# A change to a kernel

A Trainium2 kernel in raw Bass for eight cores. Each change is traced through the code before it is run; then its result is given, and at the end why.

## The inputs

From the reference program:

~~~python
D_MODEL = 1024
BATCH = 8
SEQ = 2048
DEPTH = 1
DEC_BATCH = 128
DEC_SEQ = 8
PAST_LEN = 16384
POOL_WINDOWS = (2, 4, 8, 16)
N_POOL_GROUPS = len(POOL_WINDOWS)
POOL_GROUP = D_MODEL // 8
D_POOL = N_POOL_GROUPS * POOL_GROUP
POOL_BUF = max(POOL_WINDOWS) - 1
HEAD_DIM = 128
D_HGRN = D_MODEL
N_HEADS = D_HGRN // HEAD_DIM
CHUNK = 64
D_FF = ((8 * D_MODEL // 3 + 255) // 256) * 256
D_IN = D_POOL + 4 * D_HGRN + 2 * D_MODEL
ALPHA = (2.0 * DEPTH) ** 0.25
BETA = (8.0 * DEPTH) ** -0.25
LN_EPS = 1e-5
RMS_EPS = 1e-6
def setup_inputs(seed: int = 0) -> dict:
    key = jax.random.key(seed)
    ks = jax.random.split(key, 24)
    nrm = lambda k, shape, s: jax.random.normal(k, shape, jnp.float32) * s
    Dl = DEPTH
    return {
        "x_prompt": nrm(ks[0], (BATCH, SEQ, D_MODEL), 1.0),
        "x_sample": nrm(ks[1], (DEC_BATCH, DEC_SEQ, D_MODEL), 1.0),
        "state_pool": nrm(ks[2], (Dl, DEC_BATCH, POOL_BUF, D_POOL), 1.0),
        "state_hgrn": nrm(ks[3], (Dl, DEC_BATCH, N_HEADS, HEAD_DIM, HEAD_DIM), 0.5),
        "c_prompt": nrm(ks[4], (BATCH, D_MODEL), 1.0),
        "c_sample": nrm(ks[5], (DEC_BATCH, D_MODEL), 1.0),
        "w_ada": nrm(ks[6], (Dl, D_MODEL, 6 * D_MODEL), 0.5 * D_MODEL ** -0.5),
        "b_ada": nrm(ks[7], (Dl, 6 * D_MODEL), 0.01),
        "w_in": nrm(ks[8], (Dl, D_MODEL, D_IN), D_MODEL ** -0.5),
        "w_pool_grp": nrm(ks[9], (Dl, N_POOL_GROUPS, POOL_GROUP, POOL_GROUP), POOL_GROUP ** -0.5),
        "pool_scale": 1.0 + nrm(ks[10], (Dl, D_POOL), 0.1),
        "lb_logits": nrm(ks[11], (Dl + 1, D_HGRN), 0.1),
        "hgrn_norm_w": 1.0 + nrm(ks[12], (Dl, D_HGRN), 0.1),
        "w_a": nrm(ks[13], (Dl, D_POOL, D_MODEL), BETA * D_POOL ** -0.5),
        "w_b": nrm(ks[14], (Dl, D_HGRN, D_MODEL), BETA * D_HGRN ** -0.5),
        "w_out": nrm(ks[15], (Dl, D_MODEL, D_MODEL), BETA * D_MODEL ** -0.5),
        "ln1_g": 1.0 + nrm(ks[16], (Dl, D_MODEL), 0.1),
        "ln1_b": nrm(ks[17], (Dl, D_MODEL), 0.01),
        "w_gate": nrm(ks[18], (Dl, D_MODEL, D_FF), D_MODEL ** -0.5),
        "w_up": nrm(ks[19], (Dl, D_MODEL, D_FF), D_MODEL ** -0.5),
        "w_down": nrm(ks[20], (Dl, D_FF, D_MODEL), BETA * D_FF ** -0.5),
        "ln2_g": 1.0 + nrm(ks[21], (Dl, D_MODEL), 0.1),
        "ln2_b": nrm(ks[22], (Dl, D_MODEL), 0.01),
    }
~~~

## The kernel

This version passes the check below. Parts that the changes do not touch are left out, as marked.

~~~python
import numpy as np
from contextlib import ExitStack
import concourse.bass as bass
import concourse.mybir as mybir
from concourse.bass_utils import run_bass_kernel_spmd
F32 = mybir.dt.float32
BF16 = mybir.dt.bfloat16
I32 = mybir.dt.int32
AF = mybir.ActivationFunctionType
ALU = mybir.AluOpType
ALPHA = 2.0 ** 0.25
LN_EPS = 1e-5
EPS2 = LN_EPS / (ALPHA * ALPHA)
RMS_EPS = 1e-6
NCORE = 8
NT = 2176
NWB = 6
NSTG = 3
NCONS = 1104
TILES = [(0, 512), (512, 512), (1024, 512), (1536, 512), (2048, 128)]
def build_nc():
    nc = bass.Bass("TRN2", target_bir_lowering=False)
    din = lambda n, s: nc.dram_tensor(n, list(s), F32, kind="ExternalInput").ap()
    dout = lambda n, s: nc.dram_tensor(n, list(s), F32, kind="ExternalOutput").ap()
# ... lines 25 to 44 left out
    d_x1 = nc.dram_tensor("x1s", [128, 8, NT], F32, kind="Internal").ap()
    es = ExitStack()
    with es:
        ARENA_F = 53200
        arena = es.enter_context(nc.sbuf_tensor("arena", [128, ARENA_F], F32))
        apos = [0]
        def carve_at(off, nel, dt):
            nb = nel * (2 if dt == BF16 else 4)
            assert off % 4 == 0 and off + nb <= ARENA_F * 4, "arena overflow"
            a = arena[:, off // 4:(off + nb + 3) // 4]
            return a.bitcast(BF16)[:, :nel] if dt == BF16 else a
        def carve(nel, dt):
            off = apos[0]
            apos[0] += (nel * (2 if dt == BF16 else 4) + 63) // 64 * 64
            return carve_at(off, nel, dt)
        v3 = lambda a, n0: a.rearrange("p (a b) -> p a b", a=n0)
        s3 = lambda a: a.rearrange("p (a b) -> p a b", a=16)
        CONS = carve(NCONS, F32)
        SMALL = carve(64, F32)
        IDB = carve(128, BF16)
        ONESB = carve(128, BF16)
        SM4B = carve(4, BF16)
        CTF = v3(carve(8 * 17, F32), 8)
        SCT = v3(carve(8 * 17, BF16), 8)
        BADAT = carve(48, F32)
        MODT = v3(carve(48 * 17, F32), 48)
        CO = carve(56, F32)
        WPG = v3(carve(512, BF16), 4)
        Z32 = carve(128, F32)
        LNC = carve(64, F32)
        SPL = v3(carve(24, BF16), 3)
        wbf_off = apos[0]
        WBF = [carve(2048, BF16) for _ in range(NWB)]
        STG = [None] * NSTG
        for i in reversed(range(NSTG)):
            STG[i] = carve(2048, F32)
        ut_off = apos[0]
        UT = v3(carve(8 * NT, BF16), 8)
        HT = UT
        yhg_off = apos[0]
        YHG = v3(carve(8 * NT, BF16), 8)
# ... lines 86 to 89 left out
        VX = v3(carve(4 * 128, BF16), 4)
        FA = [carve(512, F32) for _ in range(2)]
        FF = [carve(514, F32) for _ in range(2)]
        PP = [carve(512, F32) for _ in range(2)]
        RR = carve(512, F32)
        RP = [carve(16, F32) for _ in range(2)]
        QS = [carve(512, F32) for _ in range(2)]
        SG = [carve(512, F32) for _ in range(3)]
        KT = [carve(512, BF16) for _ in range(2)]
        QD = [carve(512, BF16) for _ in range(3)]
        QX = carve(128, BF16)
        Q2 = [carve(512, BF16) for _ in range(2)]
        VT = [v3(carve(512, BF16), 4) for _ in range(3)]
        AM = [v3(carve(512, BF16), 4) for _ in range(2)]
        KTT = v3(carve(512, BF16), 4)
        OSQ = carve(512, BF16)
        SH = v3(carve(8 * 128, F32), 8)
        SBF = [v3(carve(8 * 128, BF16), 8) for _ in range(3)]
        NHP = [carve(128, F32) for _ in range(2)]
        RS = [carve(17, F32) for _ in range(2)]
        RY = carve(17, F32)
        RT = carve(17, F32)
        RH = carve(17, F32)
        RSB = [v3(carve(36, BF16), 2) for _ in range(2)]
        h_end = apos[0]
        XIN = [v3(carve_at(yhg_off + i * 16384, 4096, F32), 8) for i in range(2)]
        WPGS = carve_at(yhg_off, 512, F32)
        apos[0] = g_off
        YPOOL = v3(carve(4 * NT, BF16), 4)
        mrg_off = apos[0]
        MRG = v3(carve(8 * NT, BF16), 8)
        PA, PB = [carve_at(mrg_off + i * 8448, 2064, F32) for i in range(2)]
        m_off = apos[0]
        ZP = [carve(2064, F32) for _ in range(2)]
        MT = [carve(NT, BF16) for _ in range(2)]
        ZPS = [v3(carve(16 * 24, F32), 16) for _ in range(2)]
        PAS = v3(carve_at(mrg_off + 2 * 8448, 16 * 24, F32), 16)
        PBS = v3(carve_at(mrg_off + 2 * 8448 + 1536, 16 * 24, F32), 16)
        T16 = carve_at(mrg_off + 2 * 8448 + 3072, 16, F32)
        m_end = apos[0]
        apos[0] = m_off
        TA = [carve(512, F32) for _ in range(4)]
        TM = [carve(512, F32) for _ in range(2)]
        m_end = max(m_end, apos[0])
        x2_off = mrg_off + 34816
        XR = [v3(carve_at(yhg_off, 4096, F32), 8), v3(carve_at(yhg_off + 16384, 4096, F32), 8), v3(carve_at(g_off, 4096, F32), 8)]
        RBQ = [carve_at(x2_off + 12288 + i * 1024, 512, BF16) for i in range(8)]
        TS1 = carve_at(x2_off + 12288 + 8192, 1024, F32)
        apos[0] = yhg_off
        AT, at_off = [], []
        for (_, n) in TILES:
            at_off.append(apos[0])
            AT.append(v3(carve(22 * n, BF16), 22))
        TF = [carve(512, F32) for _ in range(4)]
        WD = [carve(1408, BF16) for _ in range(4)]
        f_end = apos[0]
        apos[0] = ut_off
        WD += [carve(1408, BF16) for _ in range(12)]
        XD = [carve_at(wbf_off, 4096, F32), carve_at(wbf_off + 16384, 4096, F32),
              carve_at(at_off[0], 4096, F32), carve_at(at_off[1], 4096, F32), carve_at(at_off[2], 1024, F32)]
        XD = [v3(a, 8) for a in XD]
        RBD = [TF[i // 2].bitcast(BF16)[:, (i % 2) * 512:(i % 2 + 1) * 512] for i in range(8)]
        assert max(h_end, m_end, f_end, x2_off + 12288 + 8192 + 4096) <= ARENA_F * 4, (h_end, m_end, f_end)
        IDN32 = CONS[:, 0:128]
        MASKP = CONS[:, 128:256]
        MASKS = CONS[:, 256:384]
        INVC = v3(CONS[:, 400:464], 4)
        E64, E8 = CONS[:, 464:976], CONS[:, 976:1104]
        PSC = SMALL[:, 0:4]
# ... lines 159 to 161 left out
        PS = [es.enter_context(nc.psum_tensor("PS%d" % i, [128, 512], F32)) for i in range(8)]
        mcol = lambda pk: MODT[:, pk, 0:1]
        mrow = lambda pk: MODT[:, pk, 1:17].unsqueeze(2).to_broadcast([128, 16, 8])
        mrow8 = lambda pk: MODT[:, pk:pk + 8, 1:17].unsqueeze(3).to_broadcast([128, 8, 16, 8])
        x8 = lambda a: a.rearrange("p k (a b) -> p k a b", a=16)
        units, UI = [], {}
        def unit(kind, i, src, nel):
            UI[(kind, i)] = len(units)
            units.append((src, nel))
# ... lines 171 to 188 left out
        NU = len(units)
# ... lines 190 to 199 left out
        wslot = lambda w: WBF[w % NWB] if w < wd0 else WD[w - wd0]
        HJ = [(h, t) for h in range(8) for t in range(5)]
        NJ = len(HJ)
# ... lines 203 to 218 left out
        RO, RI, RC = [], {}, []
        def ring(kind, i, sem, v):
            RI[(kind, i)] = len(RO)
            RO.append((kind, i))
            RC.append((sem, v))
        NRING = 3
# ... lines 225 to 240 left out
        freed = {}
# ... lines 242 to 250 left out
            freed[UI[("mb", j)]] = ("mg", 4 * 5 * (j + 1))
        for u in range(4):
            freed[UI[("wo", u)]] = ("out", 40)
        for u in range(22):
            freed[UI[("gu", u)]] = ("ff", 2 * 5 * (u + 1))
        names = ["cst", "sml", "ctl", "bad", "wpl", "setup", "sct", "wpgc", "co", "mod", "modt", "modx", "cast", "xi0", "xi1", "u", "us",
                 "pf", "pq", "pg", "pv", "ktt", "att", "kv", "po", "rs", "rb",
                 "th", "fa", "qs", "kc", "sg", "os", "vt", "sb", "s0b", "np",
# ... lines 259 to 264 left out
        s = {n: es.enter_context(nc.semaphore(n)) for n in names}
        LAGS = {0: (3, 6, 4, 7), 1: (1, 3, 2, 4)}
        def ln_steps(which, kind):
            lp, lb, ls, lq = LAGS[which]
            at = {}
            for ti in range(5):
                if kind == "pair":
                    for k in range(8):
                        at.setdefault(8 * ti + k + lp, []).append(("pair", ti, k))
                    at.setdefault(8 * ti + 7 + lb, []).append(("bcast", ti, 0))
                if kind == "dve":
                    at.setdefault(8 * ti + 7 + ls, []).append(("small", ti, 0))
                    for q in range(4):
                        at.setdefault(8 * ti + 7 + lq + q, []).append(("piece", ti, q))
                if kind == "act":
                    for k in range(8):
                        at.setdefault(8 * ti + k, []).append(("pair", ti, k))
                    for q in range(4):
                        at.setdefault(8 * ti + 8 + lq + q, []).append(("piece", ti, q))
            return at
        block = es.enter_context(nc.Block())
        @block.tensor
        def _(e):
            def unit_ready(w):
                e.wait_ge(s["cast"], w + 1)
            def rbank(kind, i):
                idx = RI[(kind, i)]
                if idx >= NRING:
                    sem, v = RC[idx - NRING]
                    e.wait_ge(s[sem], v)
                return PS[idx % NRING]
            def mm8(out, wv, col, act, c0, n, sem, kc=8):
                for k in range(kc):
                    i = e.matmul(out, lhsT=wv[:, k, col:col + 128], rhs=act[:, k, c0:c0 + n], start=k == 0, stop=k == kc - 1)
                i.then_inc(sem, 1)
            def mods(i):
                w = UI[("ada", i)]
                unit_ready(w)
                wv = v3(wslot(w), 8)
                bk = rbank("mod", i)
                for jj in range(2):
                    for k in range(8):
                        m = e.matmul(bk[:, jj * 17:(jj + 1) * 17], lhsT=wv[:, k, jj * 128:(jj + 1) * 128], rhs=SCT[:, k, :], start=k == 0, stop=k == 7)
                m.then_inc(s["mod"], 1)
# ... lines 309 to 368 left out
            def sums(i):
                nt = TILES[HJ[i][1]][1] // 128
                bk = rbank("rs", i)
                e.wait_ge(s["os"], i + 1)
                for ti in range(nt):
                    m = e.matmul(bk[:, ti:ti + 1], lhsT=OSQ[:, ti * 128:(ti + 1) * 128], rhs=ONESB[:, 0:1], start=True, stop=True)
                m.then_inc(s["rs"], 1)
            def spread(i):
                h, t = HJ[i]
                nt = TILES[t][1] // 128
                bk = rbank("rb", i)
                e.wait_ge(s["nv"], 15 * (h + 1))
                for ti in range(nt):
                    for q in range(2):
                        m = e.matmul(bk[:, ti * 128:(ti + 1) * 128], lhsT=RSB[h % 2][:, q, 4 * t + ti:4 * t + ti + 1].to_broadcast([128, 128]), rhs=IDB, start=q == 0, stop=q == 1)
                m.then_inc(s["rb"], 1)
# ... lines 385 to 425 left out
            def mix(g):
                for ti, (c0, n) in enumerate(TILES):
                    y = 5 * g + ti
                    e.wait_ge(s["mt"], y + 1)
                    if y >= 4:
                        e.wait_ge(s["ypa"], y - 3)
                    e.matmul(PS[4 + y % 4][:, :n], lhsT=WPG[:, g, :], rhs=MT[g % 2][:, c0:c0 + n], start=True, stop=True).then_inc(s["yp"], 1)
# ... lines 433 to 457 left out
            def ln_part(which, part):
                kind, ti, k = part
                c, nt = 5 * which + ti, TILES[ti][1] // 128
                if kind == "pair":
                    m = 8 * c + k
                    ring_ = RBD if which else RBQ
                    if k == 0 and c:
                        e.wait_ge(s["lnv"], c)
                    for z_ in range(2):
                        e.wait_ge(s["rbq"], 2 * m + 1 + z_)
                        for tt in range(nt):
                            i = e.matmul(PS[4 + z_][:, tt:tt + 1], lhsT=ring_[2 * (m % 4) + z_][:, tt * 128:(tt + 1) * 128], rhs=ONESB[:, 0:1], start=k == 0 and tt == 0, stop=k == 7 and tt == nt - 1)
                    i.then_inc(s["lns"], 1)
                else:
                    e.wait_ge(s["lnc"], c + 1)
                    if c:
                        e.wait_ge(s["lnx"], 4 * c)
                    for z_ in range(2):
                        for tt in range(nt):
                            for q in range(3):
                                i = e.matmul(PS[6 + z_][:, tt * 128:(tt + 1) * 128], lhsT=SPL[:, q, 4 * z_ + tt:4 * z_ + tt + 1].to_broadcast([128, 128]), rhs=IDB, start=q == 0, stop=q == 2)
                        i.then_inc(s["lnb"], 1)
            e.wait_ge(s["mrg"], 40)
            steps = ln_steps(0, "pair")
            for o in range(max(steps) + 1):
                if o < 40:
                    ti, j = o // 8, o % 8
                    c0, n = TILES[ti]
                    unit_ready(UI[("wo", 3)])
                    if o >= 4:
                        e.wait_ge(s["xo"], o - 3)
                    mm8(PS[o % 4][:, :n], v3(wslot(UI[("wo", j // 2)]), 8), (j % 2) * 128, MRG, c0, n, s["out"])
                for part in steps.get(o, []):
                    ln_part(0, part)
            e.wait_ge(s["ht"], 40)
            e.wait_ge(s["lnx"], 20)
            for f in range(110):
                u, (c0, n) = f // 5, TILES[f % 5]
                unit_ready(UI[("gu", u)])
                if f >= 4:
                    e.wait_ge(s["at"], f - 3)
                wv = wslot(UI[("gu", u)])
                b0 = 2 * (f % 4)
                mm8(PS[b0][:, :n], v3(wv[:, 0:1024], 8), 0, HT, c0, n, s["ff"])
                mm8(PS[b0 + 1][:, :n], v3(wv[:, 1024:2048], 8), 0, HT, c0, n, s["ff"])
            e.wait_ge(s["at"], 110)
            steps = ln_steps(1, "pair")
            for d in range(max(steps) + 1):
                if d < 40:
# ... lines 507 to 510 left out
                        e.wait_ge(s["xd"], d - 3)
                    for kc in range(22):
                        wv = v3(WD[2 * j + kc // 11], 11)
                        i = e.matmul(PS[d % 4][:, :n], lhsT=wv[:, kc % 11, :], rhs=AT[ti][:, kc, :], start=kc == 0, stop=kc == 21)
                    i.then_inc(s["dn"], 1)
                for part in steps.get(d, []):
                    ln_part(1, part)
        @block.scalar
        def _(e):
            done = [0]
            def cast_to(w1):
                while done[0] <= min(w1, NU - 1):
                    w = done[0]
                    done[0] += 1
                    nel = units[w][1]
                    e.wait_ge(s["stg%d" % stg_slot[w]], 16 * stg_cnt[w])
                    if NWB <= w < wd0:
                        sem, v = freed[w - NWB]
                        e.wait_ge(s[sem], v)
                    if w >= wd0 + 4:
                        e.wait_ge(s["ff"], 220)
                    e.activation(out=wslot(w)[:, :nel], in_=STG[stg_slot[w]][:, :nel], func=AF.Copy).then_inc(s["cast"], 1)
            def copy_kt(i):
                nt = TILES[HJ[i][1]][1] // 128
                pkb = PS[4][:].bitcast(BF16).rearrange("p (a b) -> p a b", a=8)
                e.wait_ge(s["ktt"], i + 1)
                if i:
                    e.wait_ge(s["kv"], KV0[i])
                e.activation(out=KTT[:, :nt, :], in_=pkb[:, :nt, :], func=AF.Copy).then_inc(s["kc"], 1)
            def squares(i):
                n = TILES[HJ[i][1]][1]
                e.wait_ge(s["po"], i + 1)
                if i:
                    e.wait_ge(s["rs"], i)
                e.activation(out=OSQ[:, :n], in_=PS[7][:, :n], func=AF.Square).then_inc(s["os"], 1)
            def state_copies(i):
                h, t = HJ[i]
                if t < 4:
                    for z_ in range(2):
                        e.wait_ge(s["st"], ST0[i] + 4 * z_ + 4)
                        if i >= 2:
                            e.wait_ge(s["po"], i - 1)
                        e.activation(out=SBF[NP[i] % 3][:, 4 * z_:4 * z_ + 4, :], in_=SH[:, 4 * z_:4 * z_ + 4, :], func=AF.Copy).then_inc(s["sb"], 1)
                    if t == 3:
                        if h >= 2:
                            e.wait_ge(s["nps"], 16 * (h - 1))
                        e.activation(out=NHP[h % 2], in_=SH[:, 7, :], func=AF.Identity, scale=C1[:, h:h + 1]).then_inc(s["np"], 1)
# ... lines 558 to 614 left out
            for g in range(4):
                for ti, (c0, n) in enumerate(TILES):
# ... lines 617 to 622 left out
                    else:
                        e.wait_ge(s["zsl"], 16 * (g + 1))
                        e.activation(out=ZPS[g % 2][:, :, 16:24], in_=s3(PS[q % 4][:, 0:128]), func=AF.Copy).then_inc(s["za"], 1)
                for gg in ([g - 1] if g else []) + ([3] if g == 3 else []):
                    for ti, (c0, n) in enumerate(TILES):
                        y = 5 * gg + ti
                        e.wait_ge(s["yp"], y + 1)
                        e.activation(out=YPOOL[:, gg, c0:c0 + n], in_=PS[4 + y % 4][:, :n], func=AF.Identity, scale=PSC[:, gg:gg + 1]).then_inc(s["ypa"], 1)
            e.wait_ge(s["mt"], 20)
            e.wait_ge(s["zpo"], 64)
            e.wait_ge(s["zso"], 64)
            e.wait_ge(s["yp"], 20)
            for m in range(40):
                j, (c0, n) = m // 5, TILES[m % 5]
                bk = 4 * (m % 2)
                for z_ in range(2):
                    e.wait_ge(s["mg"], 4 * m + 2 + 2 * z_)
                    if m >= 2:
                        e.wait_ge(s["tm"], 2 * (m - 2) + 1 + z_)
                    e.activation(out=TA[2 * (m % 2) + z_][:, :n], in_=PS[bk + 1 + 2 * z_][:, :n], func=AF.Tanh, scale=0.5).then_inc(s["ta"], 1)
                if m % 5 in (1, 3):
                    cast_to(UI[("ma" if m % 5 == 1 else "mb", j + 1)] if j < 7 else UI[("wo", 1 + 2 * (m % 5 == 3))])
            def ln_part(which, part):
                kind, ti, k = part
                c, n = 5 * which + ti, TILES[ti][1]
                X = XD[ti] if which else XR[ti % 3]
                if kind == "pair":
                    m = 8 * c + k
                    ring_ = RBD if which else RBQ
                    e.wait_ge(s["xd" if which else "xo"], 8 * ti + k + 1)
                    if m >= 4:
                        e.wait_ge(s["lns"], m - 3)
                    e.activation(out=ring_[2 * (m % 4)][:, :n], in_=X[:, k, :n], func=AF.Copy).then_inc(s["rbq"], 1)
                    e.activation(out=ring_[2 * (m % 4) + 1][:, :n], in_=X[:, k, :n], func=AF.Square).then_inc(s["rbq"], 1)
                    return
                e.wait_ge(s["lnx"], 4 * c + k + 1)
                for kk in (2 * k, 2 * k + 1):
                    if which:
                        e.activation(out=X[:, kk, :n], in_=X[:, kk, :n], func=AF.Identity, scale=LG2[:, kk:kk + 1], bias=LB2[:, kk:kk + 1]).then_inc(s["yl"], 1)
                    elif ti < 4:
                        e.activation(out=HT[:, kk, TILES[ti][0]:TILES[ti][0] + n], in_=X[:, kk, :n], func=AF.Identity, scale=GS[:, kk:kk + 1], bias=BS[:, kk:kk + 1]).then_inc(s["ht"], 1)
            e.wait_ge(s["mrg"], 40)
            e.wait_ge(s["mg"], 160)
            e.wait_ge(s["modx"], 6)
            steps = ln_steps(0, "act")
            for o in range(max(steps) + 1):
                for part in steps.get(o, []):
                    ln_part(0, part)
                if o in (2, 4):
                    cast_to(UI[("gu", o // 2 - 1)])
            cast_to(UI[("gu", 3)])
            for f in range(110):
                u, (c0, n) = f // 5, TILES[f % 5]
                if f % 5 == 2:
                    cast_to(UI[("gu", u + 4)] if u < 18 else UI[("wd", u - 18)])
                e.wait_ge(s["ff"], 2 * f + 1)
                if f >= 4:
                    e.wait_ge(s["at"], f - 3)
                e.activation(out=TF[f % 4][:, :n], in_=PS[2 * (f % 4)][:, :n], func=AF.Silu).then_inc(s["fs"], 1)
            e.wait_ge(s["at"], 110)
            steps = ln_steps(1, "act")
            for d in range(max(steps) + 1):
# ... lines 685 to 689 left out
        def _(e):
            TT = lambda out, in0, in1, op: e.tensor_tensor(out=out, in0=in0, in1=in1, op=op)
            STT = lambda out, in0, sc, in1, op0, op1: e.scalar_tensor_tensor(out=out, in0=in0, scalar=sc, in1=in1, op0=op0, op1=op1)
            def TS(out, in0, s1, s2, op0, op1=None):
                if op1 is None:
                    return e.tensor_scalar(out=out, in0=in0, scalar1=s1, scalar2=None, op0=op0)
                return e.tensor_scalar(out=out, in0=in0, scalar1=s1, scalar2=s2, op0=op0, op1=op1)
            nseq = [0]
            def seq(i):
                i.then_inc(s["dv"], 1)
                nseq[0] += 1
            def seq_wait():
                e.wait_ge(s["dv"], nseq[0])
            def mods(i):
                e.wait_ge(s["mod"], i + 1)
                TT(MODT[:, 2 * i:2 * i + 2, :], v3(PS[RI[("mod", i)] % NRING][:, 0:34], 2), BADAT[:, 2 * i:2 * i + 2].unsqueeze(2).to_broadcast([128, 2, 17]), ALU.add).then_inc(s["modt"], 1)
            def phase1(t):
                c0, n = TILES[t]
                X = XIN[t % 2]
# ... lines 709 to 713 left out
                else:
                    xs = X[:, :, 0:128]
                    seq(TT(x8(xs), x8(xs), mrow8(8), ALU.mult))
                    seq_wait()
                    TT(x8(UT[:, :, c0:c0 + n]), x8(xs), mrow8(0), ALU.add).then_inc(s["u"], 1)
            def mask(i):
                h, t = HJ[i]
                n = TILES[t][1]
                nt = n // 128
                e.wait_ge(s["att"], i + 1)
                if i >= 2:
                    e.wait_ge(s["po"], i - 1)
                MK = MASKS if t == 4 else MASKP
                TT(AM[i % 2][:, :nt, :], v3(PS[3][:, :n], nt), MK.unsqueeze(1).to_broadcast([128, nt, 128]), ALU.mult).then_inc(s["am"], 1)
            def decay(i):
                h, t = HJ[i]
                n = TILES[t][1]
                L, E = (8, E8) if t == 4 else (64, E64)
                nch = n // L
                F, P = FF[i % 2], PP[i % 2]
# ... lines 734 to 774 left out
            def gated(i):
                h, t = HJ[i]
                c0, n = TILES[t]
                e.wait_ge(s["os"], i + 1)
                e.wait_ge(s["sg"], i + 1)
                STT(T1[h % 2][:, c0:c0 + n], PS[7][:, :n], NW2[:, h:h + 1], SG[i % 3][:, :n], ALU.mult, ALU.mult).then_inc(s["t1"], 1)
            def row_sums(i):
                h, t = HJ[i]
                nt = TILES[t][1] // 128
                e.wait_ge(s["rs"], i + 1)
                TS(RS[h % 2][:, 4 * t:4 * t + nt], PS[RI[("rs", i)] % NRING][:, 0:nt], 128.0 * RMS_EPS, None, ALU.add).then_inc(s["rsc"], 1)
# ... lines 786 to 810 left out
            def normed(i):
                h, t = HJ[i]
                c0, n = TILES[t]
                e.wait_ge(s["rb"], i + 1)
                e.wait_ge(s["t1"], i + 1)
                TT(YHG[:, h, c0:c0 + n], T1[h % 2][:, c0:c0 + n], PS[RI[("rb", i)] % NRING][:, :n], ALU.mult).then_inc(s["y"], 1)
# ... lines 817 to 874 left out
            for g in range(4):
                wdw = 2 << g
                Z, ZS = ZP[g % 2], ZPS[g % 2]
# ... lines 878 to 899 left out
                seq_wait()
                TT(MT[g % 2][:, 0:16], T16, Z[:, 16:32], ALU.subtract).then_inc(s["mt"], 4)
                cur = ZS
                e.wait_ge(s["za"], 5 * g + 5)
# ... lines 904 to 909 left out
                seq_wait()
                STT(s3(MT[g % 2][:, 2048:2176]), cur[:, :, 16:24], 1.0 / wdw, ZS[:, :, 16:24], ALU.mult, ALU.subtract).then_inc(s["mt"], 1)
            e.wait_ge(s["mt"], 20)
            for m in range(40):
                j, (c0, n) = m // 5, TILES[m % 5]
                bk = 4 * (m % 2)
                for z_ in range(2):
                    e.wait_ge(s["ta"], 2 * m + 1 + z_)
                    e.wait_ge(s["mg"], 4 * m + 1 + 2 * z_)
                    if m:
                        e.wait_ge(s["mrg"], m)
                    STT(TM[z_][:, :n], TA[2 * (m % 2) + z_][:, :n], 1.0, PS[bk + 2 * z_][:, :n], ALU.add, ALU.mult).then_inc(s["tm"], 1)
            def ln_part(which, part):
                kind, ti, q = part
                c, n = 5 * which + ti, TILES[ti][1]
                nt = n // 128
                X = XD[ti] if which else XR[ti % 3]
                mean, rstd = LNC[:, 0:nt], LNC[:, 4:4 + nt]
                msq, var, hx, lo = [LNC[:, 8 + 8 * a_:8 + 8 * a_ + nt] for a_ in range(4)]
                if kind == "small":
                    e.wait_ge(s["lns"], 8 * c + 8)
                    seq(TS(mean, PS[4][:, 0:nt], 1.0 / 1024, None, ALU.mult))
                    seq_wait()
                    seq(TT(msq, mean, mean, ALU.mult))
                    seq_wait()
                    STT(var, PS[5][:, 0:nt], 1.0 / 1024, msq, ALU.mult, ALU.subtract).then_inc(s["lnv"], 1)
                    e.wait_ge(s["lnv"], c + 1)
                    seq(TS(var, var, EPS2, None, ALU.add))
                    seq_wait()
                    seq(TS(rstd.bitcast(I32), var.bitcast(I32), 1, None, ALU.arith_shift_right))
                    seq_wait()
                    seq(TS(rstd.bitcast(I32), rstd.bitcast(I32), -1, 0x5f3759df, ALU.mult, ALU.add))
                    seq(TS(hx, var, -0.5, None, ALU.mult))
                    for _ in range(3):
                        seq_wait()
                        seq(TT(msq, rstd, rstd, ALU.mult))
                        seq_wait()
                        seq(TT(msq, msq, hx, ALU.mult))
                        seq_wait()
                        seq(STT(rstd, msq, 1.5, rstd, ALU.add, ALU.mult))
                    seq_wait()
                    V, L = LNC[:, 0:8], LNC[:, 32:40]
                    if c:
                        e.wait_ge(s["lnb"], 2 * c)
                    seq(e.tensor_copy(out=SPL[:, 0, :], in_=V))
                    seq_wait()
                    seq(TT(L, V, SPL[:, 0, :], ALU.subtract))
                    seq_wait()
                    seq(e.tensor_copy(out=SPL[:, 1, :], in_=L))
                    seq_wait()
                    seq(TT(L, L, SPL[:, 1, :], ALU.subtract))
                    seq_wait()
                    e.tensor_copy(out=SPL[:, 2, :], in_=L).then_inc(s["lnc"], 1)
                    return
                xs = X[:, 2 * q:2 * q + 2, :n]
                e.wait_ge(s["lnb"], 2 * c + 2)
                e.wait_ge(s["rbq"], 16 * c + 16)
                TT(xs, xs, PS[6][:, :n].unsqueeze(1).to_broadcast([128, 2, n]), ALU.subtract).then_inc(s["lnm"], 1)
                e.wait_ge(s["lnm"], 4 * c + q + 1)
                TT(xs, xs, PS[7][:, :n].unsqueeze(1).to_broadcast([128, 2, n]), ALU.mult).then_inc(s["lnx"], 1)
                if which == 0 and ti == 4 and q == 3:
                    X = XR[ti % 3][:, :, 0:128]
                    T8 = v3(TS1, 8)
                    e.wait_ge(s["xa"], 8 * 5)
                    seq(TT(x8(T8), x8(X), mrow8(32), ALU.mult))
                    seq_wait()
                    TT(x8(HT[:, :, 2048:2176]), x8(T8), mrow8(24), ALU.add).then_inc(s["ht"], 8)
            def evict(which, o):
                ti, j = o // 8, o % 8
                n = TILES[ti][1]
                sem, psem, pk = (s["xd"], s["dn"], 40) if which else (s["xo"], s["out"], 16)
                X = XD[ti] if which else XR[ti % 3]
                e.wait_ge(psem, o + 1)
                if j == 0:
                    if which:
                        e.wait_ge(s["xl%d" % ti], 16)
                    else:
                        e.wait_ge(s["xr%d" % (ti % 3)], 16 * (ti // 3 + 1))
                if ti < 4:
                    STT(X[:, j, :n], PS[o % 4][:, :n], mcol(pk + j), X[:, j, :n], ALU.mult, ALU.add).then_inc(sem, 1)
                else:
                    t_ = TS1[:, 128 * j:128 * j + 128] if which == 0 else LNTS[:, 0:128]
                    if which and j:
                        e.wait_ge(sem, o)
                    seq(TT(s3(t_), s3(PS[o % 4][:, 0:128]), mrow(pk + j), ALU.mult))
                    seq_wait()
                    TT(X[:, j, :n], t_, X[:, j, :n], ALU.add).then_inc(sem, 1)
            LNTS = Z32
            e.wait_ge(s["modx"], 6)
            e.wait_ge(s["mrg"], 40)
            steps = ln_steps(0, "dve")
            for o in range(max(steps) + 1):
                if o < 40:
                    evict(0, o)
                for part in steps.get(o, []):
                    ln_part(0, part)
            e.wait_ge(s["xsp"], 16 * 5)
            e.wait_ge(s["lns"], 40)
            for f in range(110):
                u, ti = f // 5, f % 5
                n = TILES[ti][1]
                e.wait_ge(s["fs"], f + 1)
                e.wait_ge(s["ff"], 2 * f + 2)
                TT(AT[ti][:, u, :], TF[f % 4][:, :n], PS[2 * (f % 4) + 1][:, :n], ALU.mult).then_inc(s["at"], 1)
            steps = ln_steps(1, "dve")
            for d in range(max(steps) + 1):
                if d < 40:
# ... lines 1017 to 1020 left out
        def _(e):
# ... lines 1022 to 1040 left out
            for m in range(40):
                j, (c0, n) = m // 5, TILES[m % 5]
                e.wait_ge(s["tm"], 2 * m + 2)
                e.tensor_tensor(out=MRG[:, j, c0:c0 + n], in0=TM[0][:, :n], in1=TM[1][:, :n], op=ALU.add).then_inc(s["mrg"], 1)
            for ti in range(5):
                n = TILES[ti][1]
                X = XR[ti % 3]
                for k in range(8):
                    e.wait_ge(s["lnx"], 4 * ti + k // 2 + 1)
                    if ti < 4:
                        e.wait_ge(s["ht"], 8 * ti + k + 1)
                    e.tensor_scalar(out=X[:, k, :n], in0=X[:, k, :n], scalar1=LG1[:, k:k + 1], scalar2=LB1[:, k:k + 1], op0=ALU.mult, op1=ALU.add).then_inc(s["xa"], 1)
        @block.sync
        def _(e):
            issued = [0]
            def load_to(w1):
                while issued[0] <= min(w1, NU - 1):
                    w = issued[0]
                    issued[0] += 1
                    src, nel = units[w]
                    if last_in[w] is not None:
                        e.wait_ge(s["cast"], last_in[w] + 1)
                    e.dma_start(out=STG[stg_slot[w]][:, :nel], in_=src).then_inc(s["stg%d" % stg_slot[w]], 16)
            def load_xin(t):
                c0, n = TILES[t]
                if t >= 2:
                    e.wait_ge(s["u"], t - 1)
                e.dma_start(out=XIN[t % 2][:, :, 0:n], in_=d_xT[:, :, c0:c0 + n]).then_inc(s["xi%d" % (t % 2)], 16)
            def head_out(h):
                e.wait_ge(s["np"], h + 1)
                e.dma_start(out=o_nhp[h], in_=NHP[h % 2]).then_inc(s["nps"], 16)
                e.wait_ge(s["sa"], 4 * h + 4)
                e.dma_start(out=o_nhs[:, h].rearrange("n k v -> k n v"), in_=S0).then_inc(s["s0s"], 16)
# ... lines 1074 to 1104 left out
            def load_xr(ti):
                c0, n = TILES[ti]
                e.dma_start(out=XR[ti % 3][:, :, 0:n], in_=d_xT[:, :, c0:c0 + n]).then_inc(s["xr%d" % (ti % 3)], 16)
            def spill(ti):
                c0, n = TILES[ti]
                e.wait_ge(s["xa"], 8 * ti + 8)
                if ti == 4:
                    e.wait_ge(s["ht"], 40)
                e.dma_start(out=d_x1[:, :, c0:c0 + n], in_=XR[ti % 3][:, :, 0:n]).then_inc(s["xsp"], 16)
            e.wait_ge(s["mg"], 160)
            load_xr(0)
            load_xr(1)
            load_xr(2)
            load_to(UI[("gu", 2)])
            for ti in range(5):
                spill(ti)
                if ti < 2:
                    e.wait_ge(s["xsp"], 16 * (ti + 1))
                    load_xr(ti + 3)
            load_to(UI[("wd", 5)])
            e.wait_ge(s["ff"], 220)
            e.wait_ge(s["xsp"], 16 * 5)
            def load_xd(ti):
                c0, n = TILES[ti]
                e.dma_start(out=XD[ti][:, :, 0:n], in_=d_x1[:, :, c0:c0 + n]).then_inc(s["xl%d" % ti], 16)
            load_xd(0)
            load_to(UI[("wd", 15)])
            load_xd(1)
            for ti in range(5):
# ... lines 1134 to 1137 left out
                e.wait_ge(s["yl"], 8 * ti + 8)
                e.dma_start(out=o_yT[:, :, c0:c0 + n], in_=XD[ti][:, :, 0:n]).then_inc(s["yst"], 16)
            e.wait_ge(s["yst"], 16 * 5)
            e.wait_ge(s["nps"], 16 * 8)
# ... lines 1142 to 1144 left out
    return nc
def _units(w, kc, ncol):
    Kd, N = w.shape
    assert Kd == kc * 128
    nu = N // ncol
    return np.ascontiguousarray(w.reshape(kc, 128, nu, ncol).transpose(2, 1, 0, 3).reshape(nu, 128, kc * ncol))
_NC_CACHE = {}
# ... lines 1152 to 1212 left out
def assemble_core(r):
    yT = np.asarray(r["yT"], dtype=np.float32)
    yall = yT.transpose(2, 1, 0).reshape(2176, 1024)
    y_p = yall[:2048]
    y_s = yall[2048:].reshape(16, 8, 1024)
    npp = np.asarray(r["zpp"], dtype=np.float32).transpose(2, 1, 0).reshape(15, 512)
    nps = np.asarray(r["zps"], dtype=np.float32).transpose(2, 3, 1, 0).reshape(16, 15, 512)
    return y_p, y_s, npp, np.asarray(r["nhp"], dtype=np.float32), nps, np.asarray(r["nhs"], dtype=np.float32)
def kernel(**inputs):
# ... lines 1222 to 1225 left out
    R = res.results
# ... lines 1227 to 1242 left out
~~~

## The check

Each version is built for the chip and then run in the instruction-level simulator with its race detector on. The run must end, and the outputs must be finite and agree with the reference within bounds. A version can fail by a data race, a semaphore race, a deadlock, NaN or inf, wrong values, a read of memory that it has not written, or a refusal by the build. The simulator fills memory that was never written with NaN and refuses most reads of bytes that still belong to an earlier tile.

## Change 1, to the kernel above

~~~diff
--- before.py
+++ after.py
@@ -135,20 +135,33 @@
         XR = [v3(carve_at(yhg_off, 4096, F32), 8), v3(carve_at(yhg_off + 16384, 4096, F32), 8), v3(carve_at(g_off, 4096, F32), 8)]
         RBQ = [carve_at(x2_off + 12288 + i * 1024, 512, BF16) for i in range(8)]
         TS1 = carve_at(x2_off + 12288 + 8192, 1024, F32)
-        apos[0] = yhg_off
-        AT, at_off = [], []
-        for (_, n) in TILES:
-            at_off.append(apos[0])
-            AT.append(v3(carve(22 * n, BF16), 22))
-        TF = [carve(512, F32) for _ in range(4)]
-        WD = [carve(1408, BF16) for _ in range(4)]
-        f_end = apos[0]
-        apos[0] = ut_off
-        WD += [carve(1408, BF16) for _ in range(12)]
-        XD = [carve_at(wbf_off, 4096, F32), carve_at(wbf_off + 16384, 4096, F32),
-              carve_at(at_off[0], 4096, F32), carve_at(at_off[1], 4096, F32), carve_at(at_off[2], 1024, F32)]
+        late_off = yhg_off + 64 * 1024
+        AT, S_off = [], late_off + 12 * 1024
+        for u in range(22):
+            row = []
+            for ti in range(4):
+                if u >= 6:
+                    off = yhg_off + (16 * ti + u - 6) * 1024
+                elif u >= 4:
+                    off = late_off + (4 + 2 * ti + u - 4) * 1024
+                elif ti == 3:
+                    off = late_off + u * 1024
+                else:
+                    off = x2_off + (4 * ti + u) * 1024
+                row.append(carve_at(off, 512, BF16))
+            row.append(carve_at(S_off + u * 256, 128, BF16))
+            AT.append(row)
+        spare_off = S_off + 22 * 256
+        assert spare_off + 3 * 1024 <= x2_off
+        tf_off = x2_off + 12288 + 8192 + 4096
+        TF = [carve_at(tf_off + i * 2048, 512, F32) for i in range(2)]
+        WD = [carve_at(x2_off + 12288 + i * 2816, 1408, BF16) for i in range(4)]
+        f_end = tf_off + 5 * 1024
+        WD += [carve_at(ut_off + i * 2816, 1408, BF16) for i in range(12)]
+        XD = [carve_at(wbf_off, 4096, F32), carve_at(wbf_off + 16384, 4096, F32)]
+        XD += [carve_at(yhg_off + i * 16384, 4096 if i < 2 else 1024, F32) for i in range(3)]
         XD = [v3(a, 8) for a in XD]
-        RBD = [TF[i // 2].bitcast(BF16)[:, (i % 2) * 512:(i % 2 + 1) * 512] for i in range(8)]
+        RBD = [carve_at(tf_off + i * 1024, 512, BF16) for i in range(5)] + [carve_at(spare_off + i * 1024, 512, BF16) for i in range(3)]
         assert max(h_end, m_end, f_end, x2_off + 12288 + 8192 + 4096) <= ARENA_F * 4, (h_end, m_end, f_end)
         IDN32 = CONS[:, 0:128]
         MASKP = CONS[:, 128:256]
@@ -251,8 +264,20 @@
             freed[UI[("mb", j)]] = ("mg", 4 * 5 * (j + 1))
         for u in range(4):
             freed[UI[("wo", u)]] = ("out", 40)
-        for u in range(22):
-            freed[UI[("gu", u)]] = ("ff", 2 * 5 * (u + 1))
+        FO = [(u, ti) for ti in range(2) for u in range(2)] + [(0, 2), (1, 2)]
+        FO += [(u, ti) for u in (2, 3) for ti in range(3)] + [(u, 3) for u in range(4)] + [(u, 4) for u in range(4)]
+        FSTEP = {}
+        for f, o in enumerate((19, 22, 27, 30, 40, 40, 41, 42, 43, 44, 45, 46, 47, 48, 49, 50)):
+            FSTEP.setdefault(o, []).append(f)
+        NEARLY = 16
+        FSET = [1] * 4 + [f % 2 for f in range(4, NEARLY)]
+        FO += [(u, ti) for u in range(4, 22) for ti in range(5)]
+        FSET += [f % 4 for f in range(NEARLY, 110)]
+        FPREV, before = [], {}
+        for f in range(110):
+            FPREV.append(before.get(FSET[f]))
+            before[FSET[f]] = f
+            freed[UI[("gu", FO[f][0])]] = ("ff", 2 * f + 2)
         names = ["cst", "sml", "ctl", "bad", "wpl", "setup", "sct", "wpgc", "co", "mod", "modt", "modx", "cast", "xi0", "xi1", "u", "us",
                  "pf", "pq", "pg", "pv", "ktt", "att", "kv", "po", "rs", "rb",
                  "th", "fa", "qs", "kc", "sg", "os", "vt", "sb", "s0b", "np",
@@ -466,7 +491,7 @@
                     for z_ in range(2):
                         e.wait_ge(s["rbq"], 2 * m + 1 + z_)
                         for tt in range(nt):
-                            i = e.matmul(PS[4 + z_][:, tt:tt + 1], lhsT=ring_[2 * (m % 4) + z_][:, tt * 128:(tt + 1) * 128], rhs=ONESB[:, 0:1], start=k == 0 and tt == 0, stop=k == 7 and tt == nt - 1)
+                            i = e.matmul(PS[4][:, 4 * z_ + tt:4 * z_ + tt + 1], lhsT=ring_[2 * (m % 4) + z_][:, tt * 128:(tt + 1) * 128], rhs=ONESB[:, 0:1], start=k == 0 and z_ == 0 and tt == 0, stop=k == 7 and z_ == 1 and tt == nt - 1)
                     i.then_inc(s["lns"], 1)
                 else:
                     e.wait_ge(s["lnc"], c + 1)
@@ -477,29 +502,37 @@
                             for q in range(3):
                                 i = e.matmul(PS[6 + z_][:, tt * 128:(tt + 1) * 128], lhsT=SPL[:, q, 4 * z_ + tt:4 * z_ + tt + 1].to_broadcast([128, 128]), rhs=IDB, start=q == 0, stop=q == 2)
                         i.then_inc(s["lnb"], 1)
+            def gate_up(f):
+                u, ti = FO[f]
+                c0, n = TILES[ti]
+                unit_ready(UI[("gu", u)])
+                if FPREV[f] is not None:
+                    e.wait_ge(s["at"], FPREV[f] + 1)
+                if u < 4:
+                    e.wait_ge(s["ht"], 8 * ti + 8)
+                wv = wslot(UI[("gu", u)])
+                b0 = 2 * FSET[f]
+                mm8(PS[b0][:, :n], v3(wv[:, 0:1024], 8), 0, HT, c0, n, s["ff"])
+                mm8(PS[b0 + 1][:, :n], v3(wv[:, 1024:2048], 8), 0, HT, c0, n, s["ff"])
             e.wait_ge(s["mrg"], 40)
             steps = ln_steps(0, "pair")
-            for o in range(max(steps) + 1):
+            for o in range(51):
                 if o < 40:
                     ti, j = o // 8, o % 8
                     c0, n = TILES[ti]
                     unit_ready(UI[("wo", 3)])
-                    if o >= 4:
-                        e.wait_ge(s["xo"], o - 3)
-                    mm8(PS[o % 4][:, :n], v3(wslot(UI[("wo", j // 2)]), 8), (j % 2) * 128, MRG, c0, n, s["out"])
+                    if o >= 2:
+                        e.wait_ge(s["xo"], o - 1)
+                    mm8(PS[o % 2][:, :n], v3(wslot(UI[("wo", j // 2)]), 8), (j % 2) * 128, MRG, c0, n, s["out"])
                 for part in steps.get(o, []):
                     ln_part(0, part)
-            e.wait_ge(s["ht"], 40)
+                if o == 40:
+                    e.wait_ge(s["xo"], 40)
+                for f in FSTEP.get(o, []):
+                    gate_up(f)
             e.wait_ge(s["lnx"], 20)
-            for f in range(110):
-                u, (c0, n) = f // 5, TILES[f % 5]
-                unit_ready(UI[("gu", u)])
-                if f >= 4:
-                    e.wait_ge(s["at"], f - 3)
-                wv = wslot(UI[("gu", u)])
-                b0 = 2 * (f % 4)
-                mm8(PS[b0][:, :n], v3(wv[:, 0:1024], 8), 0, HT, c0, n, s["ff"])
-                mm8(PS[b0 + 1][:, :n], v3(wv[:, 1024:2048], 8), 0, HT, c0, n, s["ff"])
+            for f in range(NEARLY, 110):
+                gate_up(f)
             e.wait_ge(s["at"], 110)
             steps = ln_steps(1, "pair")
             for d in range(max(steps) + 1):
@@ -511,7 +544,7 @@
                         e.wait_ge(s["xd"], d - 3)
                     for kc in range(22):
                         wv = v3(WD[2 * j + kc // 11], 11)
-                        i = e.matmul(PS[d % 4][:, :n], lhsT=wv[:, kc % 11, :], rhs=AT[ti][:, kc, :], start=kc == 0, stop=kc == 21)
+                        i = e.matmul(PS[d % 4][:, :n], lhsT=wv[:, kc % 11, :], rhs=AT[kc][ti], start=kc == 0, stop=kc == 21)
                     i.then_inc(s["dn"], 1)
                 for part in steps.get(d, []):
                     ln_part(1, part)
@@ -661,24 +694,32 @@
                         e.activation(out=X[:, kk, :n], in_=X[:, kk, :n], func=AF.Identity, scale=LG2[:, kk:kk + 1], bias=LB2[:, kk:kk + 1]).then_inc(s["yl"], 1)
                     elif ti < 4:
                         e.activation(out=HT[:, kk, TILES[ti][0]:TILES[ti][0] + n], in_=X[:, kk, :n], func=AF.Identity, scale=GS[:, kk:kk + 1], bias=BS[:, kk:kk + 1]).then_inc(s["ht"], 1)
+            def gate(f):
+                n = TILES[FO[f][1]][1]
+                e.wait_ge(s["ff"], 2 * f + 1)
+                if f >= 2:
+                    e.wait_ge(s["at"], f - 1)
+                e.activation(out=TF[f % 2][:, :n], in_=PS[2 * FSET[f]][:, :n], func=AF.Silu).then_inc(s["fs"], 1)
             e.wait_ge(s["mrg"], 40)
             e.wait_ge(s["mg"], 160)
             e.wait_ge(s["modx"], 6)
             steps = ln_steps(0, "act")
-            for o in range(max(steps) + 1):
+            for o in range(51):
                 for part in steps.get(o, []):
                     ln_part(0, part)
                 if o in (2, 4):
                     cast_to(UI[("gu", o // 2 - 1)])
-            cast_to(UI[("gu", 3)])
-            for f in range(110):
-                u, (c0, n) = f // 5, TILES[f % 5]
-                if f % 5 == 2:
+                if o == 39:
+                    cast_to(UI[("gu", 3)])
+                if o in (41, 43):
+                    cast_to(UI[("gu", o // 2 - 16)])
+                for f in FSTEP.get(o, []):
+                    gate(f)
+            for f in range(NEARLY, 110):
+                gate(f)
+                if FO[f][1] == 2:
+                    u = FO[f][0]
                     cast_to(UI[("gu", u + 4)] if u < 18 else UI[("wd", u - 18)])
-                e.wait_ge(s["ff"], 2 * f + 1)
-                if f >= 4:
-                    e.wait_ge(s["at"], f - 3)
-                e.activation(out=TF[f % 4][:, :n], in_=PS[2 * (f % 4)][:, :n], func=AF.Silu).then_inc(s["fs"], 1)
             e.wait_ge(s["at"], 110)
             steps = ln_steps(1, "act")
             for d in range(max(steps) + 1):
@@ -932,7 +973,7 @@
                     seq_wait()
                     seq(TT(msq, mean, mean, ALU.mult))
                     seq_wait()
-                    STT(var, PS[5][:, 0:nt], 1.0 / 1024, msq, ALU.mult, ALU.subtract).then_inc(s["lnv"], 1)
+                    STT(var, PS[4][:, 4:4 + nt], 1.0 / 1024, msq, ALU.mult, ALU.subtract).then_inc(s["lnv"], 1)
                     e.wait_ge(s["lnv"], c + 1)
                     seq(TS(var, var, EPS2, None, ALU.add))
                     seq_wait()
@@ -986,31 +1027,35 @@
                     else:
                         e.wait_ge(s["xr%d" % (ti % 3)], 16 * (ti // 3 + 1))
                 if ti < 4:
-                    STT(X[:, j, :n], PS[o % 4][:, :n], mcol(pk + j), X[:, j, :n], ALU.mult, ALU.add).then_inc(sem, 1)
+                    STT(X[:, j, :n], PS[o % (4 if which else 2)][:, :n], mcol(pk + j), X[:, j, :n], ALU.mult, ALU.add).then_inc(sem, 1)
                 else:
                     t_ = TS1[:, 128 * j:128 * j + 128] if which == 0 else LNTS[:, 0:128]
                     if which and j:
                         e.wait_ge(sem, o)
-                    seq(TT(s3(t_), s3(PS[o % 4][:, 0:128]), mrow(pk + j), ALU.mult))
+                    seq(TT(s3(t_), s3(PS[o % (4 if which else 2)][:, 0:128]), mrow(pk + j), ALU.mult))
                     seq_wait()
                     TT(X[:, j, :n], t_, X[:, j, :n], ALU.add).then_inc(sem, 1)
             LNTS = Z32
             e.wait_ge(s["modx"], 6)
             e.wait_ge(s["mrg"], 40)
+            def gate_mul(f):
+                u, ti = FO[f]
+                n = TILES[ti][1]
+                e.wait_ge(s["fs"], f + 1)
+                e.wait_ge(s["ff"], 2 * f + 2)
+                TT(AT[u][ti], TF[f % 2][:, :n], PS[2 * FSET[f] + 1][:, :n], ALU.mult).then_inc(s["at"], 1)
             steps = ln_steps(0, "dve")
-            for o in range(max(steps) + 1):
+            for o in range(51):
                 if o < 40:
                     evict(0, o)
                 for part in steps.get(o, []):
                     ln_part(0, part)
-            e.wait_ge(s["xsp"], 16 * 5)
-            e.wait_ge(s["lns"], 40)
-            for f in range(110):
-                u, ti = f // 5, f % 5
-                n = TILES[ti][1]
-                e.wait_ge(s["fs"], f + 1)
-                e.wait_ge(s["ff"], 2 * f + 2)
-                TT(AT[ti][:, u, :], TF[f % 4][:, :n], PS[2 * (f % 4) + 1][:, :n], ALU.mult).then_inc(s["at"], 1)
+                for f in FSTEP.get(o, []):
+                    gate_mul(f)
+            for f in range(NEARLY, 110):
+                if FO[f] == (6, 0):
+                    e.wait_ge(s["xsp"], 16 * 5)
+                gate_mul(f)
             steps = ln_steps(1, "dve")
             for d in range(max(steps) + 1):
                 if d < 40:
@@ -1115,7 +1160,7 @@
             load_xr(0)
             load_xr(1)
             load_xr(2)
-            load_to(UI[("gu", 2)])
+            load_to(UI[("gu", 4)])
             for ti in range(5):
                 spill(ti)
                 if ti < 2:
~~~

### Trace

1. Hunks in order.
 - Layout: `AT` becomes 22 rows of five slices over the YHG, YPOOL, MRG and `x2_off` areas. `TF` shrinks to two buffers, and `WD`, `XD`, `RBD` move.
 - Order tables: `FO`, `FSTEP`, `FSET`, `FPREV`, `NEARLY = 16`; `freed` for gu units is recomputed.
 - PE stats: both sums go into PS[4], columns 0-3 and 4-7.
 - PE: out-projection uses PS[0..1]; `gate_up` is interleaved into a 51-step loop; the down matmul reads `AT[kc][ti]`.
 - ACT: `gate(f)` is interleaved; casts of gu3 at o=39 and of gu4, gu5 at o=41, 43.
 - DVE: variance from PS[4][4:]; `evict` uses o % 2; `gate_mul` is interleaved; the `xsp` wait moves to (6,0).
 - SP: `load_to(UI[("gu", 4)])` before the spills instead of gu2.

2. Does the layout fit? From the printed carves wbf_off = 11712, ut_off = 60864, yhg_off = 95680. The definition of `g_off` is left out. If it directly follows YHG, it is 130496, which gives mrg_off = 147904 and x2_off = 182720. Then f_end = 182720 + 24576 + 5120 = 212416, against 53200*4 = 212800. `spare_off + 3*1024` = 182208, under x2_off. On that reading both asserts hold, `f_end` with 384 bytes to spare and `spare_off + 3*1024` with 512.

3. Can early `AT` writes hit live data? f=0 is (0,0), at x2_off, over TA and TM. DVE has waited `mrg` 40, so Pool's reads of TM and DVE's reads of TA (behind `tm`) are over. f=12 writes late_off, inside MRG; its `ff` wait follows PE's o=39 matmul in queue order. Rows u>=6 overlie XR, and `if FO[f] == (6, 0)` waits for `xsp` 80. `TF` overlies ZPS, and ACT has waited `mt` 20 and `zso` 64. These close.

4. Are the stats in one bank sound? `start` is set only for k=0, z_=0, tt=0. It clears the bank's written bits, so columns 1-7 overwrite at their first write and add afterwards; the Trainium skill's PSUM page states that rule. For nt=1 the columns are 0 and 4, as the DVE reads them. The next tile's first matmul waits for `lnv`, incremented by the later of the two DVE reads. Closed.

5. Do the gate/up banks collide? FSET is 1 for f=0..3 (PS[2], PS[3]), away from out's PS[0..1]. f=4 uses set 0 after `e.wait_ge(s["xo"], 40)`. f=18 has FPREV None and uses PS[4..5], after `lnx` 20, so the last stats read is over. f=19 on PS[6..7] likewise. Closed.

6. Does the interleaving advance at the first trip, o=19? PE needs ht 8. ACT's pieces for tile 0 sit at steps 15..18, and DVE's at 14..17 after the broadcast at PE step 13. PE's pair (2,0) needs lnv 2, from DVE's `small` at step 19, which precedes `gate_mul(0)`. ACT's pair (2,3) needs xo 20, from DVE's evict 19, also earlier. No cycle here.

7. A middle trip, o=39: `cast_to(UI[("gu", 3)])` also casts gu2. If the left-out unit list runs wo0..wo3, gu0.., gu2 and gu3 reuse wo0 and wo1, whose `freed` is out 40. PE's o=39 needs xo 38 and ACT work up to step 36, so it arrives. The loads of gu2..gu4 are issued before the spills; gu4's staging slot, in a three-slot rotation, waits for gu1's cast at ACT step 4, which needs only XR[0]. This advances.

8. Can the casts at o=41 and o=43 be satisfied? 41//2 - 16 = 4, so gu4, which is loaded. 43//2 - 16 = 5, so gu5. `cast_to` does `e.wait_ge(s["stg%d" % stg_slot[w]], 16 * stg_cnt[w])`, hence needs gu5's DMA. Who issues it? `load_to(UI[("gu", 4)])` issues units through gu4. The next call, `load_to(UI[("wd", 5)])`, stands after the whole `for ti in range(5): spill(ti)` loop. So gu5's load follows `spill(4)`, which waits for `xa` 40 and `ht` 40 on the same SP queue.

9. What does `spill(4)` need? Pool's tile 4 work waits up to `lnx` 20. DVE's tile 4 pieces are at 8*4 + 7 + 7 + q, that is steps 46..49, and ht 40 comes from piece q=3 at step 49. So DVE must get past steps 43, 44 and 45.

10. Can DVE pass step 43? FSTEP lists 19, 22, 27, 30, 40, 40, 41, 42, 43, so f=8 is at step 43. After `small` for tile 4, `gate_mul(8)` executes `e.wait_ge(s["fs"], f + 1)`, i.e. fs >= 9. ACT produces the ninth increment in `gate(8)`, in its own step 43. There the lines read `if o in (41, 43): cast_to(...)` first and `for f in FSTEP.get(o, []): gate(f)` second. ACT is stuck in the gu5 cast before it issues `gate(8)`. ScalarE is strict FIFO, and the wait stands ahead in its stream.

11. The loop is complete: ACT's gu5 cast waits for SP's load; SP waits in `spill(4)` for Pool's xa 40 and DVE's ht 40; DVE's step 49 waits behind `gate_mul(8)`; that waits for ACT's `gate(8)`, behind the cast.

12. Could an unseen call have loaded gu5 already? Part of SP's code before `load_xr(0)` is left out. With three staging slots in rotation, gu5 takes gu2's slot and must wait for gu2's cast, which needs out 40 and therefore the XR loads that SP issues later. An early load would stall too. Only `load_to` on SP feeds the `stg` semaphores in the printed code.

13. Remaining places, briefly. ht is raised by ACT to 32 and by DVE by 8, but DVE's last piece waits for xa 40, which follows Pool's waits through ht 32. WD[0..3] over RBQ and TS1 is written at casts from (18,2) on, long after ht 40 and the stats. XD[2..4] lie over the AT blocks of tiles 0, 1 and 2; the load waits for them are partly left out. Nothing earlier fails.

14. Weighing. The cycle of step 11 holds on every schedule, because each link is an in-order queue or a printed wait. Buffers and banks checked before it appear ordered. Forecast: the run reaches step 43 of the out-projection loop and hangs, with ACT at the gu5 cast, DVE at fs 9 and SP in `spill(4)`.

Verdict before the run: it deadlocks (chance of passing: 4 in 100).

### Result

The version deadlocked.

~~~text
DeadlockException: Deadlock detected!
simulate(): machine quiescent with 5 timeline(s) still parked — deadlock:
  Core 0: ACT waits for SP, SP waits for PL, PL waits for DVE, DVE waits for ACT.
  Core 0: ACT is stuck at I-12427 (EventSemaphore, just before kernel.py:565): stg1 (Sem199) is 352 and must be >= 368. SP I-17303 (DMACopy, kernel.py:1108) would add 16, but comes 4 instructions after I-17299, where SP is stuck; 13 more instructions would add to it.
  Core 0: SP is stuck at I-17299 (EventSemaphore, just before kernel.py:1158): xa (Sem181) is 32 and must be >= 40. PL I-17053 (TensorScalarPtr, kernel.py:1097) would add 1, but comes 1 instruction after I-17052, where PL is stuck; 7 more instructions would add to it.
  Core 0: PL is stuck at I-17052 (EventSemaphore, just before kernel.py:1097): lnx (Sem179) is 16 and must be >= 17. DVE I-15941 (TensorTensor, kernel.py:732) would add 1, but comes 13 instructions after I-15928, where DVE is stuck; 23 more instructions would add to it.
  Core 0: DVE is stuck at I-15928 (EventSemaphore, just before kernel.py:732): fs (Sem187) is 8 and must be >= 9. ACT I-12432 (Activation, kernel.py:702) would add 1, but comes 5 instructions after I-12427, where ACT is stuck; 101 more instructions would add to it.
  Core 0: PE is stuck at I-7366 (EventSemaphore, just before kernel.py:323): at (Sem188) is 8 and must be >= 9. DVE I-15930 (TensorTensor, kernel.py:732) would add 1, but comes 2 instructions after I-15928, where DVE is stuck; 101 more instructions would add to it.
~~~

## Trying a fix

Steps 8 to 11 found this fault. ACT waits for stg1 368 with 352 there, SP for xa 40 at 32, PL for lnx 17 at 16, and DVE for fs 9 at 8. The missing load of gu5 must precede `spill(4)` on SP, yet follow the load of tile 4 into XR.

~~~diff
--- before.py
+++ after.py
@@ -1163,4 +1163,6 @@
             load_to(UI[("gu", 4)])
             for ti in range(5):
+                if ti == 4:
+                    load_to(UI[("gu", 5)])
                 spill(ti)
                 if ti < 2:
~~~

The load of gu5 now waits, likely, only for the cast of gu2 at ACT step 39. Its XR loads are issued at spills 0 and 1, and `spill(3)` needs ht 32 from ACT step 42, before the cast at 43. So ACT reaches `gate(8)` and DVE reaches its pieces. `load_to` keeps its counter, so later loads keep their order. The risk is an overlap or race in the untested gate/up and down phases; their printed waits appear to hold. Chance of passing: 86 in 100.

The patched version passed the check.

The run confirms that the cycle is gone and that no fault stood behind it in the simulator; the patched version was not run on a chip. The patch cures the fault and keeps the early cast and all sixteen early gates. It gives up little: `spill(4)` now stands behind gu5's load. The wait on gu2's cast rests on left-out lines, as "likely" says. Casting only gu4 there, at step 41, should also do, since `cast_to` at f=22 covers gu5 before PE's f=25.

## Why change 1 failed

The rule that decides the case comes from the code and the message: each engine's stream waits in order, so a wait holds back everything behind it. The Trainium skill's PSUM page calls the ScalarE, VectorE and GpSimdE queues strict FIFO, so the same hang is to be expected on a chip (inferred, not run). Before the change, DVE had no `fs` wait in its out-projection loop, and ACT cast nothing beyond gu3 before its gate loop.

The trace in hindsight. The forecast was right, and steps 8 to 11 decided it. Recounted and in agreement: wbf_off 11712, x2_off 182720, f_end 212416, f=8 at step 43, tile 4 pieces at 46 to 49. Step 3 has a slip that changes nothing: of TA and TM, the 1024 bytes that f=0 writes at x2_off lie over TA alone, and the TM area lies under the blocks of tile 2, from f=4 on. Steps 2, 7, 12 and part of 13 rested on left-out lines (`g_off`, unit order, slot rotation, SP's earlier loads, the waits before the later XD loads); the message settles that SP's transfer for stg1 came only after `spill(4)`. The patched version leaves the layout, bank and statistics lines as they are, so the check raised nothing against what steps 2 to 5 closed. The trace named no second fault, and the run showed none.

To carry over. When casts or gates are moved earlier into an interleaved loop, find for each cast the SP instruction that loads its unit, and check that no wait ahead of that load on SP depends on work that the casting engine issues after the cast.
